# A change to a kernel

A Trainium2 kernel in Tile for eight cores. Each change is traced through the code before it is run; then its result is given, and at the end why.

## The inputs

From the reference program:

~~~python
D_MODEL = 1024
BATCH = 1
SEQ = 512
DEPTH = 2
CHUNK = 64
EPS = 1e-6
N_EVEN = (DEPTH + 1) // 2
N_ODD = DEPTH // 2
A_WIDTH = 512
A_BLOCKS = 8
A_BLOCK = A_WIDTH // A_BLOCKS
CONV_WIDTH = 4
RG_C = 8.0
B_HEADS = 8
B_HEAD_DIM = 64
B_WIDTH = B_HEADS * B_HEAD_DIM
LEFT_CHUNKS = 8
BAND = LEFT_CHUNKS + 1
REL_CLIP = 256
AB_IN = 2 * A_WIDTH + 3 * B_WIDTH
AB_MIX = A_WIDTH + B_WIDTH
C_HEADS = 8
C_DK = 128
C_DV = 128
C_WIDTH = C_HEADS * C_DK
C_IN = 2 * C_HEADS * C_DK + 2 * C_HEADS * C_DV
N_GROUPS = 4
EXPERTS_PER_GROUP = 8
N_EXPERTS = N_GROUPS * EXPERTS_PER_GROUP
TOP_K = 2
D_EXPERT = 512
MOE_BLOCK = 128
kernel_name = "hybrid_rglru_chunkattn_hgrn2_hmoe"
_drawn_inputs = setup_float32
def setup_float32(seed: int = 0) -> dict:
    key = jax.random.key(0)
    ks = jax.random.split(key, 24)
    def nrm(k, shape, scale):
        return jax.random.normal(k, shape, jnp.float32) * scale
    u = jax.random.uniform(ks[11], (N_EVEN, A_WIDTH), jnp.float32, minval=0.9, maxval=0.999)
    log_a = jnp.log(u) / RG_C
    rg_lambda = log_a - jnp.log(-jnp.expm1(log_a))
    return {
        "x": nrm(ks[0], (BATCH, SEQ, D_MODEL), 1.0),
        "norm_mix_g": 1.0 + nrm(ks[1], (DEPTH, D_MODEL), 0.02),
        "norm_ffn_g": 1.0 + nrm(ks[2], (DEPTH, D_MODEL), 0.02),
        "norm_final_g": 1.0 + nrm(ks[3], (D_MODEL,), 0.02),
        "ab_w_in": nrm(ks[4], (N_EVEN, D_MODEL, AB_IN), D_MODEL ** -0.5),
        "ab_conv_w": nrm(ks[5], (N_EVEN, CONV_WIDTH, A_WIDTH), CONV_WIDTH ** -0.5),
        "ab_conv_b": nrm(ks[6], (N_EVEN, A_WIDTH), 0.01),
        "rg_w_a": nrm(ks[7], (N_EVEN, A_BLOCKS, A_BLOCK, A_BLOCK), A_BLOCK ** -0.5),
        "rg_b_a": nrm(ks[8], (N_EVEN, A_WIDTH), 0.01),
        "rg_w_x": nrm(ks[9], (N_EVEN, A_BLOCKS, A_BLOCK, A_BLOCK), A_BLOCK ** -0.5),
        "rg_b_x": nrm(ks[10], (N_EVEN, A_WIDTH), 0.01),
        "rg_lambda": rg_lambda,
        "attn_rel_bias": nrm(ks[12], (N_EVEN, B_HEADS, 2 * REL_CLIP + 1), 0.1),
        "ab_w_out": nrm(ks[13], (N_EVEN, AB_MIX, D_MODEL), AB_MIX ** -0.5),
        "c_w_in": nrm(ks[14], (N_ODD, D_MODEL, C_IN), D_MODEL ** -0.5),
        "c_lb_logits": nrm(ks[15], (N_ODD + 1, C_WIDTH), 0.5),
        "c_norm_g": 1.0 + nrm(ks[16], (N_ODD, C_HEADS * C_DV), 0.02),
        "c_w_out": nrm(ks[17], (N_ODD, C_HEADS * C_DV, D_MODEL), (C_HEADS * C_DV) ** -0.5),
        "moe_router_group": nrm(ks[18], (DEPTH, D_MODEL, N_GROUPS), D_MODEL ** -0.5),
        "moe_router_expert": nrm(ks[19], (DEPTH, D_MODEL, N_EXPERTS), D_MODEL ** -0.5),
        "moe_w_gate": nrm(ks[20], (DEPTH, N_EXPERTS, D_MODEL, D_EXPERT), D_MODEL ** -0.5),
        "moe_w_up": nrm(ks[21], (DEPTH, N_EXPERTS, D_MODEL, D_EXPERT), D_MODEL ** -0.5),
        "moe_w_down": nrm(ks[22], (DEPTH, N_EXPERTS, D_EXPERT, D_MODEL), D_EXPERT ** -0.5),
    }
def setup_float32(seed=0):
    import zlib
    import numpy as np
    out = dict(_drawn_inputs(seed))
    spreads = {}
    factors = {'norm_final_g': 8.991, 'rg_b_a': 22.563, 'rg_b_x': 5.039, 'c_norm_g': 3.296}
    for name, (base, spread) in spreads.items():
        noise = np.random.default_rng([zlib.crc32(name.encode()), seed]).standard_normal(out[name].shape)
        drawn = base * np.exp(spread * noise) if base else spread * noise
        out[name] = __import__('jax').numpy.asarray(drawn.astype(out[name].dtype))
    for name, factor in factors.items():
        out[name] = (out[name] * factor).astype(out[name].dtype)
    return out
def setup_inputs():
    return {k: jnp.asarray(v).astype(jnp.bfloat16) for k, v in setup_float32(0).items()}
~~~

## The kernel

This version passes the check below. Parts that the changes do not touch are left out, as marked.

~~~python
import contextlib
import ml_dtypes
import numpy as np
import concourse.bass as bass
from concourse import mybir
from concourse.kernels.custom_comms import mesh
BF = mybir.dt.bfloat16
F32 = mybir.dt.float32
FR = mybir.dt.float32r
U8 = mybir.dt.uint8
I32 = mybir.dt.int32
ACT = mybir.ActivationFunctionType
OP = mybir.AluOpType
AX = mybir.AxisListType
G = [list(range(8))]
C8 = ("core_a", "core_b", "hbm")
CAP = 64
EPS = 1e-6
OVERFLOW = False
PACE = (2, 4, 0, 0)
def input_shard_spec():
    return {
# ... lines 23 to 40 left out
def const_table():
    p = np.arange(128)[:, None]
    f = np.arange(128)[None, :]
    ident = (p == f)
    anti = (p + f == 127)
    tri = (p < f)
    iota = np.broadcast_to(np.arange(1, CAP + 1)[None, :], (128, CAP))
    causal = ((p % 32) <= np.arange(32)[None, :])
    return np.ascontiguousarray(np.concatenate([ident, anti, tri, causal, iota], axis=1).astype(ml_dtypes.bfloat16))
def kernel(tc, ins, outs):
    with contextlib.ExitStack() as es:
        Kernel(tc, ins, outs, es).run()
class Kernel:
    def __init__(self, tc, ins, outs, es):
        self.tc, self.nc, self.ins, self.out = tc, tc.nc, ins, outs[0]
        self.cp = es.enter_context(tc.sbuf_pool(name="cp", bufs=1))
        self.wp = es.enter_context(tc.sbuf_pool(name="wp", bufs=4))
        self.ps = es.enter_context(tc.psum_pool(name="ps", bufs=8))
    def bank(self, shape, dt=F32):
        return self.ps.tile(shape, dt, name="bank", tag="bank")
    @contextlib.contextmanager
    def exchange(self, *outs):
        with self.tc.collective(replica_groups=G, shared_outs=list(outs), sems=len(outs)) as cc:
            sems = list(cc.sems)
            def send(dst, src, **pattern):
                sem = sems.pop(0)
                inc = cc.remote_dma_broadcast_einops(dst, src, remote_sem=sem, **(pattern or {"repeat": "R p f -> S p R f"}))
                cc.wait_inc(sem, inc, acquire=[dst])
            yield send
    def table(self, name):
        return self.nc.scalar.preload_act_table_set(name)
    def after(self, inst, gate):
        info = mybir.DependencyInfo(mybir.DependencyClass.Sync, mybir.DependencyReason.DATA)
        self.tc.add_manual_dep(inst.ins, gate.ins.name, info, reason="pace")
    def run(self):
        with self.tc.manual_schedule(engines={mybir.EngineType.Activation}):
            self.body()
    def body(self):
        with self.stage("m0"):
            self.load_early()
            self.prep()
            hT = self.mixer0()
            hT = self.project(0, hT)
        with self.stage("e0"):
            hT = self.moe(0, hT)
        with self.stage("m1"):
            hT = self.mixer1(hT)
            hT = self.project(1, hT)
        with self.stage("e1"):
            self.moe(1, hT)
    @contextlib.contextmanager
    def stage(self, name):
        with self.tc.sbuf_pool(name=name, bufs=1, reuse_waits="tile") as self.sp:
            yield
    def load_early(self):
        nc, ins, cp, sp = self.nc, self.ins, self.cp, self.sp
        self.wif = sp.tile([128, 8, 320], FR, name="wif")
        self.xn = sp.tile([128, 4, 1024], BF, name="xn", tag="xn")
        xv = ins["x"][0].rearrange("(t p) d -> p t d", p=128)
        tab = const_table()
        self.cb = cp.tile([128, tab.shape[1]], BF, name="cb")
        nc.scalar.dma_start(out=self.cb[:], in_=nc.inline_tensor(tab, name="cst_tab")[:, :])
        for t in range(4):
            nc.sync.dma_start(out=self.xn[:, t, :], in_=xv[:, t, :])
        self.rowsA = sp.tile([32, 128], BF, name="rowsA")
        nc.vector.memset(self.rowsA[:], 0.0)
        q = nc.scalar
        q.dma_start(out=self.rowsA[0:8, :], in_=ins["norm_mix_g"][0].rearrange("(k p) -> k p", p=128))
        ext = sp.tile([1, 640], BF, name="ext")
        q.dma_start(out=ext[0:1, 0:384], in_=ins["attn_rel_bias"][0, :, 129:513])
        g = nc.gpsimd
        self.spid = nc.sync.partition_id()
        self.vpid = nc.vector.partition_id()
        self.wi = sp.tile([128, 8, 320], BF, name="wi", tag="wi")
        wv = ins["ab_w_in"][0].rearrange("(k p) c -> p k c", p=128)
        for j in range(5):
            nc.sync.dma_start(out=self.wi[:, :, j * 64:(j + 1) * 64], in_=wv[:, :, bass.ds(self.spid * 64 + j * 512, 64)])
        q.dma_start(out=self.rowsA[8:12, 0:64], in_=ins["ab_conv_w"][0])
        q.dma_start(out=self.rowsA[12:13, 0:64], in_=ins["ab_conv_b"][:, :])
# ... lines 120 to 123 left out
        self.wgb = sp.tile([64, 2, 64], BF, name="wgb")
# ... lines 125 to 127 left out
        extd = nc.dram_tensor("extd", [1, 640], BF)
        g.dma_start(out=extd[:, :], in_=ext[:])
        self.toep = sp.tile([128, 512], BF, name="toep")
        src = extd[0:1, 0:512]
        g.dma_start(out=self.toep[:], in_=bass.AP(src.tensor, src.offset, [[1, 128], [1, 512]]))
        self.rowsB = cp.tile([64, 128], BF, name="rowsB")
# ... lines 134 to 138 left out
        self.wr = cp.tile([128, 2, 36], BF, name="wr")
# ... lines 140 to 144 left out
        self.wo = [cp.tile([128, 8, 128], BF, name="wo%d" % l) for l in range(2)]
        self.wc = cp.tile([128, 8, 512], BF, name="wc")
        self.gfin = cp.tile([128, 128], BF, name="gfin")
# ... lines 148 to 156 left out
    def piece(self, dst, src):
        self.pieces.append((dst, src))
    def expert_pieces(self, l):
        ins, wp = self.ins, self.wp
        for e in range(4):
            wg = wp.tile([128, 8, 512], BF, name="wg")
            wu = wp.tile([128, 8, 512], BF, name="wu")
            wd = wp.tile([128, 4, 1024], BF, name="wd")
            for w, name in ((wg, "moe_w_gate"), (wu, "moe_w_up"), (wd, "moe_w_down")):
                v = ins[name][l, e].rearrange("(k p) f -> p k f", p=128)
                n = v.shape[1] // 2
                for h in range(2):
                    self.piece(w[:, h * n:(h + 1) * n, :], v[:, h * n:(h + 1) * n, :])
            self.wexp.append((wg, wu, wd))
    def fetch(self, n, gate=None):
        for _ in range(min(n, len(self.pieces))):
            dst, src = self.pieces.pop(0)
            d = self.nc.sync.dma_start(out=dst, in_=src)
            if gate is not None:
                self.after(d, gate)
    def prep(self):
        nc, cp, sp = self.nc, self.cp, self.sp
        cb = self.cb
        self.table("natural_log_exp_and_others")
        self.idb, self.anti, self.tri, self.iota = cb[:, 0:128], cb[:, 128:256], cb[:, 256:384], cb[:, 416:416 + CAP]
        self.hGh = [cp.tile([128, 8, 256], BF, name="hGh%d" % h) for h in range(2)]
        self.lgG = [cp.tile([128, 8, 74], F32, name="lgG%d" % h) for h in range(2)]
        self.onesb = cp.tile([128, 128], BF, name="onesb")
        nc.vector.memset(self.onesb[:], 1.0)
        self.eps = cp.tile([128, 1], F32, name="eps")
        nc.vector.memset(self.eps[:], EPS)
        self.idf = cp.tile([128, 128], F32, name="idf")
        nc.gpsimd.tensor_copy(self.idf[:], self.idb)
        self.causal_i = cp.tile([128, 32], I32, name="ci")
        nc.gpsimd.tensor_copy(self.causal_i[:], cb[:, 384:416])
        self.va = sp.tile([128, 32], F32, name="va")
    def prep_gates(self):
        nc, sp, va = self.nc, self.sp, self.va
        t = sp.tile([64, 8], F32, name="lamt")
# ... lines 196 to 212 left out
        self.c8 = sp.tile([64, 2], F32, name="c8")
        v.tensor_scalar(self.c8[:, 0:1], t[:, 6:7], 4.0, None, OP.mult)
        v.tensor_scalar(self.c8[:, 1:2], t[:, 6:7], -4.0, None, OP.mult)
        self.hb = sp.tile([128, 1], F32, name="hb")
        v.tensor_scalar(self.hb[:], va[:, 14:15], 0.5, None, OP.mult)
        self.dconv = sp.tile([64, 4, 2, 64], FR, name="dconv")
        for j in range(4):
            v.tensor_scalar(self.dconv[:, j], self.idf[0:64, 0:64].unsqueeze(1).to_broadcast([64, 2, 64]), va[0:64, 8 + j:9 + j], None, OP.mult)
        self.wgr = sp.tile([64, 128], FR, name="wgr")
        v.tensor_copy(self.wgr[:], self.wgb[:].rearrange("p a b -> p (a b)"))
    def prep_late(self):
        nc, cp = self.nc, self.cp
        pv = self.bank([128, 64], BF)
        nc.tensor.transpose(pv[:], self.rowsB[:], self.idb[0:64, 0:64])
        vec = cp.tile([128, 64], F32, name="vec")
        self.vec = vec
        nc.vector.tensor_copy(vec[:], pv[:])
        self.wrf = cp.tile([128, 2, 36], F32, name="wrf")
        for l in range(2):
            nc.vector.tensor_scalar(self.wrf[:, l, :], self.wr[:, l, :], vec[:, bass.ds(self.vpid + 8 * l, 1)], None, OP.mult)
        lt = cp.tile([128, 8], F32, name="lbt")
        nc.vector.tensor_tensor(lt[:, 0:1], vec[:, 25:26], vec[:, 26:27], OP.subtract)
        nc.scalar.activation(lt[:, 1:2], lt[:, 0:1], ACT.Tanh, scale=0.5)
        nc.vector.tensor_scalar(lt[:, 2:3], lt[:, 1:2], -0.25, 0.25, OP.mult, OP.add)
        nc.vector.tensor_scalar(lt[:, 3:4], lt[:, 1:2], 0.25, 0.75, OP.mult, OP.add)
        nc.vector.tensor_scalar(lt[:, 4:5], lt[:, 2:3], -1.0, None, OP.mult)
        self.fb, self.fa, self.nfb = lt[:, 2:3], lt[:, 3:4], lt[:, 4:5]
    def rstd_of(self, ss, n, name):
        nc = self.nc
        o = self.sp.tile([128, n], F32, name="rstd_" + name)
        nc.scalar.activation(o[:], ss, ACT.Ln, scale=1.0 / 1024, bias=self.eps[:])
        nc.scalar.activation(o[:], o[:], ACT.Exp, scale=-0.5)
        return o
    def warm(self, n):
        pw = self.bank([128, 480])
        for _ in range(n):
            self.nc.tensor.matmul(pw[:], lhsT=self.idb, rhs=self.cb[:, 0:480], start=True, stop=True)
    def bcast_rows(self, rstd):
        nc, sp = self.nc, self.sp
        hl = sp.tile([128, 2, 4], BF, name="rhl")
        nc.vector.tensor_copy(hl[:, 0], rstd[:])
        nc.vector.tensor_tensor(hl[:, 1], rstd[:], hl[:, 0], OP.subtract)
        pb = self.bank([128, 512])
        for t in range(4):
            for j in range(2):
                nc.tensor.matmul(pb[:, t * 128:(t + 1) * 128], lhsT=hl[:, j, t:t + 1].to_broadcast([128, 128]), rhs=self.idb,
                                 start=j == 0, stop=j == 1)
        rb = sp.tile([128, 512], F32, name="rb")
        nc.scalar.copy(rb[:], pb[:])
        return rb
    def mixer0(self):
        nc, sp, va = self.nc, self.sp, self.va
        ss = sp.tile([128, 4], F32, name="ss0")
        junk = sp.tile([128, 1024], BF, name="junk", tag="junk")
        xT = sp.tile([128, 8, 512], FR, name="xT")
        for t in range(4):
            nc.scalar.activation(junk[:], self.xn[:, t, :], ACT.Square, accum_out=ss[:, t:t + 1])
            for h in range(2):
                pt = self.bank([128, 4, 128], BF)
                for k in range(4):
                    kk = h * 4 + k
                    nc.tensor.transpose(pt[:, k, :], self.xn[:, t, kk * 128:(kk + 1) * 128], self.idb)
                o = xT[:, h * 4:h * 4 + 4, t * 128:(t + 1) * 128]
                if h and t:
                    nc.scalar.copy(o, pt[:])
                else:
                    nc.vector.tensor_copy(o, pt[:])
        self.warm(9)
        pv = self.bank([128, 32], BF)
        nc.tensor.transpose(pv[:], self.rowsA[:], self.idb[0:32, 0:32])
        nc.vector.tensor_copy(va[:], pv[:])
        rstd = self.rstd_of(ss[:], 4, "a")
        for k in range(8):
            g = va[:, k:k + 1]
            nc.vector.tensor_scalar(self.wif[:, k, :], self.wi[:, k, :], g, None, OP.mult)
        wi = self.wif
        zA = self.bank([128, 512])
        zB = self.bank([128, 512])
        zV = self.bank([64, 512])
        for k in range(8):
            nc.tensor.matmul(zA[:], lhsT=wi[:, k, 0:128], rhs=xT[:, k, :], start=k == 0, stop=k == 7)
        rb = self.bcast_rows(rstd)
        for k in range(8):
            nc.tensor.matmul(zB[:], lhsT=wi[:, k, 128:256], rhs=xT[:, k, :], start=k == 0, stop=k == 7)
        self.prep_gates()
        self.fetch(16)
        xa = sp.tile([64, 515], FR, name="xa", tag="xa")
        nc.gpsimd.memset(xa[:, 0:3].bitcast(F32), 0.0)
        nc.vector.tensor_tensor(xa[:, 3:515], zA[0:64, :], rb[0:64, :], OP.mult)
        self.table("gelu_apprx_tanh_and_others")
        ga = sp.tile([64, 512], F32, name="ga", tag="ga")
        nc.vector.tensor_tensor(ga[:], zA[64:128, :], rb[64:128, :], OP.mult)
        gel = sp.tile([64, 512], F32, name="gel")
# ... lines 306 to 308 left out
            nc.tensor.matmul(pc[:], lhsT=self.dconv[:, j].rearrange("p a b -> p (a b)"), rhs=xa[:, j:j + 512], start=j == 0, stop=j == 3)
        for k in range(8):
            nc.tensor.matmul(zV[:], lhsT=wi[:, k, 256:320], rhs=xT[:, k, :], start=k == 0, stop=k == 7)
        qT = sp.tile([64, 512], FR, name="qT")
        kT = sp.tile([64, 512], FR, name="kT")
        nc.vector.scalar_tensor_tensor(qT[:], zB[0:64, :], 0.125, rb[0:64, :], OP.mult, OP.mult)
        nc.vector.tensor_tensor(kT[:], zB[64:128, :], rb[64:128, :], OP.mult)
        xc = sp.tile([128, 512], FR, name="xc")
        nc.scalar.activation(xc[:], pc[:], ACT.Identity, bias=va[:, 12:13])
        xcf = xc[:].bitcast(F32)
        pr = self.bank([128, 512])
        nc.tensor.matmul(pr[:], lhsT=self.wgr[:], rhs=xc[0:64, :], start=True, stop=True)
        th = sp.tile([128, 512], F32, name="th")
        nc.scalar.activation(th[:], pr[:], ACT.Tanh, scale=0.5, bias=self.hb[:])
        tt = sp.tile([64, 512], F32, name="ttanh", tag="ttanh")
        nc.scalar.activation(tt[:], th[0:64, :], ACT.Tanh, scale=self.c8[:, 1:2], bias=self.c8[:, 1:2])
        self.prep_late()
        self.table("natural_log_exp_and_others")
        td = sp.tile([128, 128], BF, name="td")
        nc.vector.tensor_copy(td[:], self.toep[:, 0:128])
        nc.vector.memset(td[0:64, 0:64], -1e30)
        vT = sp.tile([64, 512], BF, name="vT")
        nc.vector.tensor_tensor(vT[:], zV[:], rb[0:64, :], OP.mult)
        pvt = self.bank([128, 4, 64], BF)
        for t in range(4):
            nc.tensor.transpose(pvt[:, t, :], vT[:, t * 128:(t + 1) * 128], self.idb[0:64, 0:64])
        v = sp.tile([128, 4, 64], BF, name="v")
        nc.vector.tensor_copy(v[:], pvt[:])
        pSs = []
        for t in range(4):
            L = (t + 1) * 128
            pS = self.bank([128, 512])
            nc.tensor.matmul(pS[:, 0:L], lhsT=qT[:, t * 128:L], rhs=kT[:, 0:L], start=True, stop=False, skip_group_check=True)
            for k in range(t + 1):
                tp = td[:] if k == t else self.toep[:, (t - k) * 128:(t - k + 1) * 128]
                nc.tensor.matmul(pS[:, k * 128:(k + 1) * 128], lhsT=tp, rhs=self.anti, start=False, stop=k == t, skip_group_check=True)
            pSs.append(pS)
        a = sp.tile([64, 512], F32, name="a")
        l1 = sp.tile([64, 512], F32, name="l1")
        l2 = sp.tile([64, 512], F32, name="l2", tag="junk")
        ix = sp.tile([64, 512], F32, name="ix", tag="xa")
        hs = sp.tile([64, 512], F32, name="hs", tag="ga")
        mix = [sp.tile([128, 256], BF, name="mixA%d" % h) for h in range(2)]
        P = sp.tile([128, 4, 512], BF, name="P", tag="wi")
        mx = sp.tile([128, 4, 4], F32, name="mx")
        py = self.bank([128, 512])
        for t in range(4):
            nc.vector.tensor_reduce(mx[:, t, 0:1], pSs[t][:, 0:(t + 1) * 128], AX.X, OP.max, negate=True)
        def exp_of(t):
            L = (t + 1) * 128
            nc.scalar.activation(P[:, t, 0:L], pSs[t][:, 0:L], ACT.Exp, bias=mx[:, t, 0:1], accum_out=mx[:, t, 1:2])
        def attend(t):
            L = (t + 1) * 128
            nc.vector.reciprocal(mx[:, t, 2:3], mx[:, t, 1:2])
            nc.vector.tensor_scalar(P[:, t, 0:L], P[:, t, 0:L], mx[:, t, 2:3], None, OP.mult)
            pT = self.bank([128, 4, 128], BF)
            for k in range(t + 1):
                nc.tensor.transpose(pT[:, k, :], P[:, t, k * 128:(k + 1) * 128], self.idb)
            PT = sp.tile([128, 4, 128], BF, name="PT", bufs=2)
            nc.vector.tensor_copy(PT[:, 0:t + 1, :], pT[:, 0:t + 1, :])
            for k in range(t + 1):
                nc.tensor.matmul(py[64:128, t * 128:L], lhsT=v[:, k, :], rhs=PT[:, k, :], start=k == 0, stop=k == t)
# ... lines 371 to 379 left out
        attend(1)
        nc.vector.scalar_tensor_tensor(ix[:], ix[:], 0.5, l1[:], OP.mult, OP.mult)
        exp_of(2)
        exp_of(3)
        for h in range(2):
            sl = slice(h * 256, h * 256 + 256)
            if h == 0:
                nc.vector.tensor_tensor_scan(hs[:, sl], a[:, sl], ix[:, sl], 0.0, OP.mult, OP.add)
            else:
                nc.vector.tensor_tensor_scan(hs[:, sl], a[:, sl], ix[:, sl], hs[:, 255:256], OP.mult, OP.add)
                attend(2)
                attend(3)
            nc.vector.tensor_tensor(mix[h][0:64, :], hs[:, sl], gel[:, sl], OP.mult)
            nc.scalar.copy(mix[h][64:128, :], py[64:128, sl])
        xres = sp.tile([128, 512], F32, name="xres", tag="ttanh")
        nc.gpsimd.tensor_copy(xres[:].unsqueeze(1), xT[:].bitcast(F32)[:, bass.ds(nc.gpsimd.partition_id(), 1), :])
        return mix, xres
    def project(self, l, arg):
        nc, cp = self.nc, self.cp
        mix, res = arg
        both = self.sp.tile([128, 2, 8, 256], BF, name="mixG", tag="xn")
        mixG = [both[:, h] for h in range(2)]
        hp = self.bank([128, 512])
        hT = cp.tile([128, 512], F32, name="hT%d" % l)
        with self.exchange(*mixG) as send:
            for h in range(2):
                send(mixG[h], mix[h][:])
        for h in range(2):
            sl = slice(h * 256, h * 256 + 256)
            for r in range(8):
                i = nc.tensor.matmul(hp[:, sl], lhsT=self.wo[l][:, r, :], rhs=mixG[h][:, r, :], start=r == 0, stop=r == 7)
                if h == 0 and r == 0:
                    self.fetch(2, i)
            nc.vector.tensor_tensor(hT[:, sl], hp[:, sl], res[:, sl], OP.add)
        return hT
    def moe(self, l, hT):
        nc, tc, cp, sp = self.nc, self.tc, self.cp, self.sp
        last = l == 1
        sq = sp.tile([128, 512], BF, name="sq")
        pn = self.bank([128, 512])
        lgG, hGh, rstd = self.lgG, self.hGh, []
        lt = sp.tile([128, 4, 37], F32, name="lt")
        hn = None
        with self.exchange(lgG[0][:], lgG[1][:], hGh[0][:], hGh[1][:]) as send:
            for h in range(2):
                sl = slice(h * 256, h * 256 + 256)
                lg = self.bank([128, 2, 37])
                nc.scalar.activation(sq[:, sl], hT[:, sl], ACT.Square)
                for t in range(2):
                    s2 = slice(h * 256 + t * 128, h * 256 + t * 128 + 128)
                    nc.tensor.matmul(lg[:, t, 0:36], lhsT=hT[:, s2], rhs=self.wrf[:, l, :], start=True, stop=True)
                    nc.tensor.matmul(lg[:, t, 36:37], lhsT=sq[:, s2], rhs=self.onesb[:, 0:1], start=True, stop=True)
                lgs = sp.tile([128, 74], F32, name="lgs%d" % h)
                nc.vector.tensor_copy(lgs[:], lg[:].rearrange("p t c -> p (t c)"))
                send(lgG[h][:], lgs[:])
                for t in range(2):
                    s2 = slice(h * 256 + t * 128, h * 256 + t * 128 + 128)
                    nc.tensor.transpose(pn[:, s2], hT[:, s2], self.idf[:])
            if last:
                hn = cp.tile([128, 512], F32, name="hn32")
                nc.scalar.copy(hn[:], pn[:])
            for h in range(2):
                nc.vector.tensor_reduce(lt[:, 2 * h:2 * h + 2, :].rearrange("p t c -> p (t c)"), lgG[h][:].rearrange("p r c -> p c r"), AX.X, OP.add)
                rs = self.rstd_of(lt[:, 2 * h:2 * h + 2, 36], 2, "m%d" % h)
                rstd.append(rs)
                hb = sp.tile([128, 2, 128], BF, name="hb%d" % h)
                for t in range(2):
                    nc.scalar.activation(hb[:, t, :], pn[:, h * 256 + t * 128:h * 256 + t * 128 + 128], ACT.Copy, scale=rs[:, t:t + 1])
                send(hGh[h][:], hb[:].rearrange("p t d -> p (t d)"))
        s4 = sp.tile([128, 4, 8], F32, name="s4")
        col = lambda j: s4[:, :, j:j + 1]
        gl = lt[:, :, 0:4]
        nc.vector.tensor_reduce(col(0), gl, AX.X, OP.max)
        g4 = sp.tile([128, 4, 4], F32, name="g4")
        nc.vector.tensor_tensor(g4[:], gl, col(0).to_broadcast([128, 4, 4]), OP.subtract)
        oh = sp.tile([128, 4, 4], F32, name="oh")
        nc.vector.tensor_scalar(oh[:], g4[:], 0.0, -1e30, OP.is_lt, OP.mult)
        el = sp.tile([128, 4, 32], F32, name="el")
        nc.vector.tensor_tensor(el[:].rearrange("p t (g e) -> p t g e", g=4),
                                lt[:, :, 4:36].rearrange("p t (g e) -> p t g e", g=4),
                                oh[:].unsqueeze(3).to_broadcast([128, 4, 4, 8]), OP.add)
        nc.vector.tensor_reduce(col(2), el[:], AX.X, OP.max)
        o1 = sp.tile([128, 4, 32], F32, name="o1")
# ... lines 463 to 466 left out
        o2 = sp.tile([128, 4, 32], F32, name="o2")
        nc.vector.tensor_tensor(o2[:], el[:], col(3).to_broadcast([128, 4, 32]), OP.is_equal)
        mine = bass.ds(self.vpid * 4, 4)
        A = sp.tile([128, 4, 4], BF, name="A")
# ... lines 471 to 475 left out
        pos = sp.tile([128, 4, 4], F32, name="pos")
        i = nc.vector.scalar_tensor_tensor(pos[:], pp[:], 1.0, A[:], OP.add, OP.mult)
        self.fetch(30 if last else 8, i)
        S = self.slots(pos, hGh)
# ... lines 480 to 490 left out
        gt = sp.tile([128, 2, 4, 4], F32, name="gt")
# ... lines 492 to 494 left out
        ghl = sp.tile([128, 4, 2, 4], BF, name="ghl")
        nc.vector.tensor_copy(ghl[:, :, 0, :], gt[:, 0])
        nc.vector.tensor_tensor(ghl[:, :, 1, :], gt[:, 0], ghl[:, :, 0, :], OP.subtract)
        Aall = sp.tile([128, 4, 32], BF, name="Aall")
        nc.vector.tensor_tensor(Aall[:], o1[:], o2[:], OP.add)
        pcnt = self.bank([128, 32])
        for t in range(4):
            nc.tensor.matmul(pcnt[:], lhsT=self.onesb[:], rhs=Aall[:, t, :], start=t == 0, stop=t == 3)
        cnt = sp.tile([128, 1], I32, name="cnt")
        nc.vector.tensor_reduce(cnt[:], pcnt[:], AX.X, OP.max)
        xg = self.dispatch(l, S, hGh)
        gs = self.slot_gates(S, ghl)
        PT = self.slots_T(S, U8)
        PTu = sp.tile([128, 8, 1024], U8, name="PTu")
        PTG = sp.tile([128, 8, 1024], BF, name="PTG")
        YG = [sp.tile([128, 8, 128], BF, name="YG%d" % pr) for pr in range(2)]
        self.table("silu_and_others")
        with self.exchange(PTu[:], YG[0][:], YG[1][:]) as send:
            send(PTu[:], PT[:].rearrange("p s t -> p (s t)"))
            for pr in range(2):
                Y = self.experts(l, pr, xg, gs, pace=True)
                send(YG[pr][:], Y[:], rearrange="R P S F -> S P R F")
                if pr == 0:
                    for r in range(8):
                        if r % 2:
                            nc.scalar.copy(PTG[:, r, :], PTu[:, r, :])
                        else:
                            nc.vector.tensor_copy(PTG[:, r, :], PTu[:, r, :])
        self.table("natural_log_exp_and_others")
        if OVERFLOW:
# ... lines 525 to 531 left out
        if not last:
            po = [self.bank([128, 256]) for _ in range(2)]
            h2 = cp.tile([128, 512], F32, name="h2")
            h16 = cp.tile([128, 512], BF, name="h16")
            for s in range(2):
                for h in range(2):
                    sl = slice(h * 256, h * 256 + 256)
                    for r in range(8):
                        mm = nc.tensor.matmul(po[h][:], lhsT=YG[s][:, r, :], rhs=PTG[:, r, s * 512 + h * 256:s * 512 + h * 256 + 256],
                                         start=s == 0 and r == 0, stop=s == 1 and r == 7)
            self.fetch(1, mm)
            for h in range(2):
                sl = slice(h * 256, h * 256 + 256)
                nc.vector.tensor_tensor(h16[:, sl], po[h][:], hT[:, sl], OP.add)
                nc.vector.tensor_tensor(h2[:, sl], po[h][:], hT[:, sl], OP.add)
            return h2, h16
        po = [self.bank([128, 128]) for _ in range(4)]
        for s in range(2):
            for t in range(4):
                for r in range(8):
                    nc.tensor.matmul(po[t][:], lhsT=PTG[:, r, s * 512 + t * 128:s * 512 + (t + 1) * 128],
                                     rhs=YG[s][:, r, :], start=s == 0 and r == 0, stop=s == 1 and r == 7)
        h3 = sp.tile([128, 4, 128], F32, name="h3")
        pay = [sp.tile([128, 130], F32, name="pay%d" % h) for h in range(2)]
        sq3 = sp.tile([128, 4, 128], F32, name="sq3")
        ob = sp.tile([128, 4, 1024], BF, name="ob")
        ov = self.out[0].rearrange("(t p) d -> p t d", p=128)
        payG = [sp.tile([128, 8, 130], F32, name="payG%d" % h) for h in range(2)]
        with self.exchange(payG[0][:], payG[1][:]) as send:
            for h in range(2):
                t2 = slice(2 * h, 2 * h + 2)
                for t in range(2):
                    nc.vector.tensor_tensor(h3[:, 2 * h + t], po[2 * h + t][:], hn[:, h * 256 + t * 128:h * 256 + t * 128 + 128], OP.add)
                    nc.scalar.activation(sq3[:, 2 * h + t], h3[:, 2 * h + t], ACT.Square, accum_out=pay[h][:, 128 + t:129 + t])
                nc.vector.tensor_tensor(pay[h][:, 0:128].bitcast(BF).rearrange("p (t d) -> p t d", t=2), h3[:, t2],
                                        self.gfin[:].unsqueeze(1).to_broadcast([128, 2, 128]), OP.mult)
                send(payG[h][:], pay[h][:])
        for h in range(2):
            st = sp.tile([128, 2], F32, name="st%d" % h)
# ... lines 571 to 580 left out
    def slots(self, pos, hG):
        nc = self.nc
        P = self.sp.tile([128, 4, 4, CAP], BF, name="Pd")
        for t in range(4):
            nc.vector.tensor_tensor(P[:, t], pos[:, t, :].unsqueeze(2).to_broadcast([128, 4, CAP]),
                                    self.iota.unsqueeze(1).to_broadcast([128, 4, CAP]), OP.is_equal)
        return P
    def dispatch(self, l, P, hGh):
        nc = self.nc
        xg = self.sp.tile([128, 8, 4 * CAP], BF, name="xg")
        for k2 in range(4):
            px = self.bank([128, 2, 4 * CAP])
            for j in range(2):
                k = k2 * 2 + j
                for t in range(4):
                    nc.tensor.matmul(px[:, j, :], lhsT=hGh[t // 2][:, k, (t % 2) * 128:(t % 2) * 128 + 128],
                                     rhs=P[:, t].rearrange("p e s -> p (e s)"), start=t == 0, stop=t == 3)
                g = self.vec[:, 8 * l + k:8 * l + k + 1]
                if j == 0:
                    nc.scalar.activation(xg[:, k, :], px[:, j, :], ACT.Copy, scale=g)
                else:
                    nc.vector.tensor_scalar(xg[:, k, :], px[:, j, :], g, None, OP.mult)
        return xg
    def slot_gates(self, P, ghl):
        nc = self.nc
        gs = self.sp.tile([128, 2, 2, 4], F32, name="gs")
        gc = self.sp.tile([128, 2], F32, name="gc")
        pg = self.bank([128, 2, 8])
        w = 2 * CAP
        for pr in range(2):
            for t in range(4):
                nc.tensor.matmul(pg[0:w, pr, :], lhsT=P[:, t, 2 * pr:2 * pr + 2].rearrange("p e s -> p (e s)"),
                                 rhs=ghl[:, t].rearrange("p a e -> p (a e)"), start=t == 0, stop=t == 3)
        nc.vector.tensor_copy(gs[0:w].rearrange("p r a e -> p (r a e)"), pg[0:w].rearrange("p r c -> p (r c)"))
        for pr in range(2):
            for j in range(2):
                sl = slice(CAP * j, CAP * j + CAP)
                e = 2 * pr + j
                nc.vector.tensor_tensor(gc[sl, pr:pr + 1], gs[sl, pr, 0, e:e + 1], gs[sl, pr, 1, e:e + 1], OP.add)
        return gc
    def slots_T(self, P, dt=BF):
        nc = self.nc
        w = 2 * CAP
        PT = self.sp.tile([128, 2, 512], dt, name="PT%d" % (dt == BF))
        if w < 128:
            nc.vector.memset(PT[:], 0.0)
        for s in range(2):
            pt = self.bank([128, 512], BF)
            for t in range(4):
                nc.tensor.transpose(pt[0:w, t * 128:(t + 1) * 128], P[:, t, 2 * s:2 * s + 2].rearrange("p e s -> p (e s)"), self.idb)
            nc.scalar.copy(PT[0:w, s, :], pt[0:w, :])
        return PT
    def experts(self, l, pr, xg, gc, pace=False):
        nc, sp = self.nc, self.sp
        w = 2 * CAP
        Y = sp.tile([128, 8, 128], BF, name="Y", bufs=2)
# ... lines 637 to 639 left out
        for j in range(2):
# ... lines 641 to 643 left out
            sg = sp.tile([128, 4 * CAP], F32, name="sg", bufs=2)
            he = sp.tile([128, 4, CAP], BF, name="he", bufs=4)
# ... lines 646 to 668 left out
    def overflow(self, l, pos, hGh, ghl, res, last):
        nc, tc, sp = self.nc, self.tc, self.sp
        acc = sp.tile([128, 8, 512], BF, name="acc")
        nc.vector.memset(acc[:], 0.0)
        with tc.For_i(0, 512 // CAP - 1):
            nc.vector.tensor_scalar(pos[:], pos[:], float(-CAP), None, OP.add)
            P = self.slots(pos, hGh)
            xg = self.dispatch(l, P, hGh)
            gc = self.slot_gates(P, ghl)
            PT = self.slots_T(P)
# ... lines 679 to 684 left out
        accG = sp.tile([128, 8, 512], BF, name="accG")
# ... lines 686 to 695 left out
    def mixer1(self, arg):
        nc, sp, vec = self.nc, self.sp, self.vec
        hT, h16 = arg
        hGh = self.hGh
        sq = sp.tile([128, 512], BF, name="sq1")
        s1 = sp.tile([128, 4], F32, name="s1")
        sG = self.cp.tile([128, 8, 4], F32, name="sG")
# ... lines 703 to 714 left out
        def project_z(n, j, h):
            for k in range(8):
                i = nc.tensor.matmul(z[n][h][:], lhsT=wc[:, k, j * 128:(j + 1) * 128], rhs=hGh[h][:, k, :], start=k == 0, stop=k == 7)
            return i
        project_z("f", 1, 0)
        project_z("f", 1, 1)
        st = sp.tile([128, 4], F32, name="st1")
        nc.vector.tensor_reduce(st[:], sG[:].rearrange("p r t -> p t r"), AX.X, OP.add)
        rstd = self.rstd_of(st[:], 4, "c")
# ... lines 724 to 732 left out
        tf = sp.tile([128, 512], F32, name="tf")
        zz = sp.tile([128, 512], F32, name="zz", tag="zz")
        sq_ = sp.tile([128, 512], F32, name="silq")
        HALF = [slice(0, 256), slice(256, 512)]
        for h, sl in enumerate(HALF):
            nc.vector.tensor_tensor(tf[:, sl], z["f"][h][:], rb[:, sl], OP.mult)
            nc.scalar.activation(tf[:, sl], tf[:, sl], ACT.Tanh, scale=0.5)
        for h, sl in enumerate(HALF):
# ... lines 741 to 743 left out
        kk = sp.tile([128, 512], F32, name="kk")
        lf = sp.tile([128, 512], F32, name="lf")
        rm = sp.tile([128, 512], F32, name="rm")
        nc.gpsimd.memset(rm[:], 1.0)
        nc.gpsimd.memset(rm[:].rearrange("p (c s) -> p c s", s=32)[:, :, 0:1], 0.0)
        b = sp.tile([128, 16, 32], F32, name="b")
        bf = b[:].rearrange("p c s -> p (c s)")
        d = sp.tile([128, 16, 32], F32, name="d")
        df = d[:].rearrange("p c s -> p (c s)")
        gm = sp.tile([128, 16], F32, name="gm")
        e1 = sp.tile([128, 512], F32, name="e1")
        e2 = sp.tile([128, 512], F32, name="e2")
        qh = sp.tile([128, 512], BF, name="qh")
        kh = sp.tile([128, 512], BF, name="kh")
        v = sp.tile([128, 4, 128], BF, name="v1")
        for h, sl in enumerate(HALF):
# ... lines 760 to 762 left out
        vp = sp.tile([128, 4, 4, 128], BF, name="vp")
        nc.gpsimd.memset(vp[:], 0.0)
        Af = sp.tile([128, 4, 128], BF, name="Af")
# ... lines 766 to 770 left out
        for h, sl in enumerate(HALF):
# ... lines 772 to 788 left out
        sg = sp.tile([128, 512], F32, name="silg")
        zg = sp.tile([128, 512], F32, name="zg", tag="zz")
        for h, sl in enumerate(HALF):
# ... lines 792 to 797 left out
        kn = sp.tile([128, 4, 128], BF, name="kn")
# ... lines 799 to 809 left out
        for t in range(4):
            for r in range(4):
                o = t * 128 + r * 32
                nc.tensor.matmul(pa[32 * r:32 * r + 32, t, :], lhsT=kh[:, o:o + 32], rhs=qh[:, o:o + 32], start=True, stop=True)
        for r in range(4):
            sl = slice(32 * r, 32 * r + 32)
            nc.vector.copy_predicated(Af[sl, :, 32 * r:32 * r + 32], self.causal_i[sl, :].unsqueeze(1).to_broadcast([32, 4, 32]), pa[sl, :, :])
        Vst = sp.tile([128, 16, 128], F32, name="Vst")
        Wst = sp.tile([128, 16, 128], BF, name="Wst")
        nc.vector.tensor_copy(Vst[:, 0, :], pU[0][:, 0, :])
        for c in range(1, 16):
            nc.scalar.activation(Wst[:, c, :], Vst[:, c - 1, :], ACT.Copy, scale=gm[:, c - 1:c])
            if c < 15:
                nc.vector.scalar_tensor_tensor(Vst[:, c, :], Vst[:, c - 1, :], gm[:, c - 1:c], pU[c // 4][:, c % 4, :], OP.mult, OP.add)
        mix = [sp.tile([128, 256], BF, name="mixC%d" % h) for h in range(2)]
        for h in range(2):
            po = self.bank([128, 256])
            for t2 in range(2):
                t = 2 * h + t2
                nc.tensor.matmul(po[:, t2 * 128:(t2 + 1) * 128], lhsT=v[:, t, :], rhs=Af[:, t, :], start=True, stop=False, skip_group_check=True)
                for r in range(4):
                    c = t * 4 + r
                    if c > 0:
                        nc.tensor.matmul(po[:, t2 * 128 + r * 32:t2 * 128 + r * 32 + 32], lhsT=Wst[:, c, :], rhs=qh[:, c * 32:c * 32 + 32],
                                         start=False, stop=r == 3, skip_group_check=True)
            osq = sp.tile([128, 256], BF, name="osq%d" % h)
            nc.scalar.activation(osq[:], po[:], ACT.Square)
            pq = self.bank([128, 256])
            nc.tensor.matmul(pq[:], lhsT=self.onesb[:], rhs=osq[:], start=True, stop=True)
            rl = sp.tile([128, 256], F32, name="rl%d" % h)
            nc.scalar.activation(rl[:], pq[:], ACT.Ln, scale=1.0 / 128, bias=self.eps[:])
            nc.scalar.activation(rl[:], rl[:], ACT.Exp, scale=-0.5)
            osb = sp.tile([128, 256], F32, name="osb%d" % h)
# ... lines 843 to 846 left out
~~~

## The check

Each version is built for the chip and then run in the instruction-level simulator with its race detector on. The run must end, and the outputs must be finite and agree with the reference within bounds. A version can fail by a data race, a semaphore race, a deadlock, NaN or inf, wrong values, a read of memory that it has not written, or a refusal by the build. The simulator fills memory that was never written with NaN and refuses most reads of bytes that still belong to an earlier tile. Tile gives a tile its slot at its first write; tiles of one tag take their slots in the order in which the code first writes them, while other ready work may be reordered; a deadlock over slots is found when the kernel is built. The race detector takes semaphore waits and drains, with what follows from them, as order. Queue order serves between TensorE's matmuls and transposes, except in the row-tile case below; on another engine it does not order a compute instruction's write after an earlier compute instruction's read, whatever the distance. It also counts as data races, when nothing orders them, two engines on one PSUM bank and 32-partition quadrant, reads included; two matmuls from different row tiles of one tiling mode into one bank and quadrant; and two Pool instructions in which different Q7 cores both read or both write the same 16 partitions, the cores being counted from each operand's start partition. A wait on an engine's compute instruction covers its earlier compute instructions. Most reads of SBUF or PSUM bytes last written under another tensor's name are refused, padding included.

## Change 1, to the kernel above

~~~diff
--- before.py
+++ after.py
@@ -79,15 +79,13 @@
         with self.stage("m0"):
             self.load_early()
             self.prep()
-            hT = self.mixer0()
-            hT = self.project(0, hT)
+            mix = self.mixer0()
         with self.stage("e0"):
-            hT = self.moe(0, hT)
+            h = self.moe(0, mix)
         with self.stage("m1"):
-            hT = self.mixer1(hT)
-            hT = self.project(1, hT)
+            mix = self.mixer1(h)
         with self.stage("e1"):
-            self.moe(1, hT)
+            self.moe(1, mix)
     @contextlib.contextmanager
     def stage(self, name):
         with self.tc.sbuf_pool(name=name, bufs=1, reuse_waits="tile") as self.sp:
@@ -95,7 +93,7 @@
     def load_early(self):
         nc, ins, cp, sp = self.nc, self.ins, self.cp, self.sp
         self.wif = sp.tile([128, 8, 320], FR, name="wif")
-        self.xn = sp.tile([128, 4, 1024], BF, name="xn", tag="xn")
+        self.xn = sp.tile([128, 4, 1024], BF, name="xn")
         xv = ins["x"][0].rearrange("(t p) d -> p t d", p=128)
         tab = const_table()
         self.cb = cp.tile([128, tab.shape[1]], BF, name="cb")
@@ -180,6 +178,7 @@
         self.table("natural_log_exp_and_others")
         self.idb, self.anti, self.tri, self.iota = cb[:, 0:128], cb[:, 128:256], cb[:, 256:384], cb[:, 416:416 + CAP]
         self.hGh = [cp.tile([128, 8, 256], BF, name="hGh%d" % h) for h in range(2)]
+        self.mixG = cp.tile([128, 2, 8, 256], BF, name="mixG")
         self.lgG = [cp.tile([128, 8, 74], F32, name="lgG%d" % h) for h in range(2)]
         self.onesb = cp.tile([128, 128], BF, name="onesb")
         nc.vector.memset(self.onesb[:], 1.0)
@@ -239,7 +238,7 @@
         self.fb, self.fa, self.nfb = lt[:, 2:3], lt[:, 3:4], lt[:, 4:5]
     def rstd_of(self, ss, n, name):
         nc = self.nc
-        o = self.sp.tile([128, n], F32, name="rstd_" + name)
+        o = self.cp.tile([128, n], F32, name="rstd_" + name)
         nc.scalar.activation(o[:], ss, ACT.Ln, scale=1.0 / 1024, bias=self.eps[:])
         nc.scalar.activation(o[:], o[:], ACT.Exp, scale=-0.5)
         return o
@@ -277,7 +276,7 @@
                     nc.scalar.copy(o, pt[:])
                 else:
                     nc.vector.tensor_copy(o, pt[:])
-        self.warm(9)
+        self.warm(15)
         pv = self.bank([128, 32], BF)
         nc.tensor.transpose(pv[:], self.rowsA[:], self.idb[0:32, 0:32])
         nc.vector.tensor_copy(va[:], pv[:])
@@ -325,8 +324,9 @@
         self.prep_late()
         self.table("natural_log_exp_and_others")
         td = sp.tile([128, 128], BF, name="td")
-        nc.vector.tensor_copy(td[:], self.toep[:, 0:128])
-        nc.vector.memset(td[0:64, 0:64], -1e30)
+        nc.gpsimd.memset(td[0:64, 0:64], -1e30)
+        nc.scalar.copy(td[0:64, 64:128], self.toep[0:64, 64:128])
+        nc.scalar.copy(td[64:128, :], self.toep[64:128, 0:128])
         vT = sp.tile([64, 512], BF, name="vT")
         nc.vector.tensor_tensor(vT[:], zV[:], rb[0:64, :], OP.mult)
         pvt = self.bank([128, 4, 64], BF)
@@ -348,7 +348,7 @@
         l2 = sp.tile([64, 512], F32, name="l2", tag="junk")
         ix = sp.tile([64, 512], F32, name="ix", tag="xa")
         hs = sp.tile([64, 512], F32, name="hs", tag="ga")
-        mix = [sp.tile([128, 256], BF, name="mixA%d" % h) for h in range(2)]
+        mix = [self.cp.tile([128, 256], BF, name="mix%d" % h) for h in range(2)]
         P = sp.tile([128, 4, 512], BF, name="P", tag="wi")
         mx = sp.tile([128, 4, 4], F32, name="mx")
         py = self.bank([128, 512])
@@ -391,61 +391,58 @@
                 attend(3)
             nc.vector.tensor_tensor(mix[h][0:64, :], hs[:, sl], gel[:, sl], OP.mult)
             nc.scalar.copy(mix[h][64:128, :], py[64:128, sl])
-        xres = sp.tile([128, 512], F32, name="xres", tag="ttanh")
+        xres = self.cp.tile([128, 512], F32, name="xres")
         nc.gpsimd.tensor_copy(xres[:].unsqueeze(1), xT[:].bitcast(F32)[:, bass.ds(nc.gpsimd.partition_id(), 1), :])
         return mix, xres
-    def project(self, l, arg):
-        nc, cp = self.nc, self.cp
+    def moe(self, l, arg):
+        nc, tc, cp, sp = self.nc, self.tc, self.cp, self.sp
+        last = l == 1
         mix, res = arg
-        both = self.sp.tile([128, 2, 8, 256], BF, name="mixG", tag="xn")
-        mixG = [both[:, h] for h in range(2)]
-        hp = self.bank([128, 512])
+        hp = [self.bank([128, 256]) for _ in range(2)]
         hT = cp.tile([128, 512], F32, name="hT%d" % l)
+        mixG = [self.mixG[:, h] for h in range(2)]
+        sq = cp.tile([128, 512], BF, name="sq")
+        lgG, hGh, rstd = self.lgG, self.hGh, []
+        lt = cp.tile([128, 4, 37], F32, name="lt")
+        lgs = [cp.tile([128, 74], F32, name="lgs%d" % h) for h in range(2)]
+        hb = [cp.tile([128, 2, 128], BF, name="hb%d" % h) for h in range(2)]
+        hn = cp.tile([128, 512], F32, name="hn32") if last else None
+        PEV = {mybir.EngineType.PE, mybir.EngineType.DVE}
         with self.exchange(*mixG) as send:
             for h in range(2):
                 send(mixG[h], mix[h][:])
-        for h in range(2):
-            sl = slice(h * 256, h * 256 + 256)
-            for r in range(8):
-                i = nc.tensor.matmul(hp[:, sl], lhsT=self.wo[l][:, r, :], rhs=mixG[h][:, r, :], start=r == 0, stop=r == 7)
-                if h == 0 and r == 0:
-                    self.fetch(2, i)
-            nc.vector.tensor_tensor(hT[:, sl], hp[:, sl], res[:, sl], OP.add)
-        return hT
-    def moe(self, l, hT):
-        nc, tc, cp, sp = self.nc, self.tc, self.cp, self.sp
-        last = l == 1
-        sq = sp.tile([128, 512], BF, name="sq")
-        pn = self.bank([128, 512])
-        lgG, hGh, rstd = self.lgG, self.hGh, []
-        lt = sp.tile([128, 4, 37], F32, name="lt")
-        hn = None
-        with self.exchange(lgG[0][:], lgG[1][:], hGh[0][:], hGh[1][:]) as send:
+        with tc.manual_schedule(engines=PEV), self.exchange(lgG[0][:], lgG[1][:], hGh[0][:], hGh[1][:]) as send:
             for h in range(2):
                 sl = slice(h * 256, h * 256 + 256)
+                for r in range(8):
+                    i = nc.tensor.matmul(hp[h][:], lhsT=self.wo[l][:, r, :], rhs=mixG[h][:, r, :], start=r == 0, stop=r == 7)
+                    if h == 0 and r == 0:
+                        self.fetch(2, i)
+                nc.vector.tensor_tensor(hT[:, sl], hp[h][:], res[:, sl], OP.add)
                 lg = self.bank([128, 2, 37])
                 nc.scalar.activation(sq[:, sl], hT[:, sl], ACT.Square)
                 for t in range(2):
                     s2 = slice(h * 256 + t * 128, h * 256 + t * 128 + 128)
                     nc.tensor.matmul(lg[:, t, 0:36], lhsT=hT[:, s2], rhs=self.wrf[:, l, :], start=True, stop=True)
-                    nc.tensor.matmul(lg[:, t, 36:37], lhsT=sq[:, s2], rhs=self.onesb[:, 0:1], start=True, stop=True)
-                lgs = sp.tile([128, 74], F32, name="lgs%d" % h)
-                nc.vector.tensor_copy(lgs[:], lg[:].rearrange("p t c -> p (t c)"))
-                send(lgG[h][:], lgs[:])
                 for t in range(2):
                     s2 = slice(h * 256 + t * 128, h * 256 + t * 128 + 128)
-                    nc.tensor.transpose(pn[:, s2], hT[:, s2], self.idf[:])
-            if last:
-                hn = cp.tile([128, 512], F32, name="hn32")
-                nc.scalar.copy(hn[:], pn[:])
+                    nc.tensor.matmul(lg[:, t, 36:37], lhsT=sq[:, s2], rhs=self.onesb[:, 0:1], start=True, stop=True)
+                nc.vector.tensor_copy(lgs[h][:], lg[:].rearrange("p t c -> p (t c)"))
+                send(lgG[h][:], lgs[h][:])
+            pn = self.bank([128, 512])
+            for t in range(4):
+                s2 = slice(t * 128, t * 128 + 128)
+                nc.tensor.transpose(pn[:, s2], hT[:, s2], self.idf[:])
+            self.warm(14)
             for h in range(2):
                 nc.vector.tensor_reduce(lt[:, 2 * h:2 * h + 2, :].rearrange("p t c -> p (t c)"), lgG[h][:].rearrange("p r c -> p c r"), AX.X, OP.add)
                 rs = self.rstd_of(lt[:, 2 * h:2 * h + 2, 36], 2, "m%d" % h)
                 rstd.append(rs)
-                hb = sp.tile([128, 2, 128], BF, name="hb%d" % h)
                 for t in range(2):
-                    nc.scalar.activation(hb[:, t, :], pn[:, h * 256 + t * 128:h * 256 + t * 128 + 128], ACT.Copy, scale=rs[:, t:t + 1])
-                send(hGh[h][:], hb[:].rearrange("p t d -> p (t d)"))
+                    nc.scalar.activation(hb[h][:, t, :], pn[:, h * 256 + t * 128:h * 256 + t * 128 + 128], ACT.Copy, scale=rs[:, t:t + 1])
+                send(hGh[h][:], hb[h][:].rearrange("p t d -> p (t d)"))
+            if last:
+                nc.scalar.copy(hn[:], pn[:])
         s4 = sp.tile([128, 4, 8], F32, name="s4")
         col = lambda j: s4[:, :, j:j + 1]
         gl = lt[:, :, 0:4]
@@ -821,7 +818,7 @@
             nc.scalar.activation(Wst[:, c, :], Vst[:, c - 1, :], ACT.Copy, scale=gm[:, c - 1:c])
             if c < 15:
                 nc.vector.scalar_tensor_tensor(Vst[:, c, :], Vst[:, c - 1, :], gm[:, c - 1:c], pU[c // 4][:, c % 4, :], OP.mult, OP.add)
-        mix = [sp.tile([128, 256], BF, name="mixC%d" % h) for h in range(2)]
+        mix = [self.cp.tile([128, 256], BF, name="mix%d" % h) for h in range(2)]
         for h in range(2):
             po = self.bank([128, 256])
             for t2 in range(2):
~~~

### Trace

1. The hunks, in order.
 - body: `project` goes, and `moe` takes `(mix, res)`.
 - `xn` loses its shared tag. `mixG` [128,2,8,256] BF becomes a `cp` tile.
 - `rstd_of` allocates in `cp`. `warm(9)` becomes `warm(15)`.
 - `td` is built by one Pool memset and two ScalarE copies.
 - `mix0`/`mix1` and `xres` move to `cp`. `xres` no longer uses tag `ttanh`.
 - `moe`: `hp` is two banks. `sq`, `lt`, `lgs`, `hb` move to `cp`. PE and DVE are manually scheduled, there is a `warm(14)`, and `hn` is copied after the sends.
 - mixer1's `mix` moves to `cp`.

2. `td`. The memset covers rows 0-63, columns 0-63. The copies cover rows 0-63, columns 64-127, and rows 64-127, columns 0-127. Together that is all 128x128 bytes with no overlap. The reader is `tp = td[:] if k == t`. Source and destination start partitions are 0/0 and 64/64. Pool touches SBUF only. Every byte has a writer under the name `td`, so this closes.

3. Is `mixG` safe to write in layer 1 while layer 0 still reads it? It is one tile, written through `exchange(*mixG)` with a semaphore per half, and the wait carries `acquire=[dst]`. The layer 0 readers are the `hp` matmuls. Their results feed `hT`, `lgs` and the exchange of `lgG`, on which everything later on each core rests, the second `mix` included. Layer 1's sends therefore come after all of those reads on every peer. Both `mixG` halves are fully written: 8 ranks x 256 columns each.

4. Data moved from stage to `cp`: who writes it first? `mix[h][0:64]` is written by DVE and `[64:128]` by ScalarE. `xres` is written by Pool and read in `hT` as `res[:, sl]`. `sq[:, sl]` is written by Square before `lhsT=sq[:, s2]`. `lgs[h]` is copied from all 74 columns of `lg`, which the 36-wide and 1-wide matmuls fill per t. `lt` halves are written by the reduces before `gl`. Nothing is read unwritten.

5. PSUM. Live in `moe`: `hp` 2, `lg` 2, `pn` 1, the warm bank 1, so six of eight. PE writes `hp[1]` for h=1 and DVE reads `hp[0]` for h=0: different banks. `pn` is written by four transposes, then read by ScalarE only. `lg` has `start=True` on disjoint columns, and no group accumulates after another's clear: all are single matmuls. No conflict appears.

6. Can program order on PE and DVE block? PE order: `hp[0]`, `lg[0]`, `hp[1]`, `lg[1]`, transposes, warm. DVE: `hT` half 0, `lgs[0]`, `hT` half 1, `lgs[1]`, reduces. `lg[0]` column 36 needs Square 0, which needs `hT` half 0, which needs `hp[0]`. Each wait points to an earlier line. ScalarE order is Square 0, Square 1, then Ln/Exp/Copy, then `hn`. No cycle. `fetch(2, i)` gates SP DMAs on a PE matmul, which does not wait on these weights.

7. Names reused in `cp` with bufs=1: `mix0`/`mix1`, `sq`, `lt`, `lgs0`/`lgs1`, `hb0`/`hb1`, `rstd_m0`/`rstd_m1`. Each second first-write is in layer 1, after every printed use of the first copy. The parameter table is named `lbt`, so it does not share with `lt`.

8. Space, per partition. `cp` gains `mixG` 8192, `xres` 2048, `mix` 1024, `sq` 1024, `lt` 608, `lgs` 640, `hb` 1024, and rstd tiles about 128: about 14.7 KB. This is not small, so a sum is due.

9. `wp`: three names x 4 x 8192 = 98304.
 `cp` before: `cb` 960, `hGh` 8192, `lgG` 4736, `onesb` 256, `idf` 512, `ci` 128, `rowsB` 128, `wr` 160, `wo` 4096, `wc` 8192, `gfin` 256, `vec` 256, `wrf` 288, `hT0`/`hT1` 4096, `h2` 2048, `h16` 1024, `hn32` 2048, `sG` 128, small ones about 64: about 37570. After: about 52260.

10. Stage `m0`, printed tiles: `wif` 10240, `xn` 8192, `rowsA` 256, `ext` 1280, `wi` 5120, `wgb` 256, `toep` 1024, `va` 128, `dconv` 2048, `wgr` 512, `xT` 16384, junk 2048, `rb` 2048, `xa` 2080, `ga` 2048, `gel` 2048, `qT`/`kT`/`xc`/`th`/`ttanh` 10240, `td` 256, `vT` 1024, `v` 512, `a`/`l1` 4096, `PT` 2048: 73888. Before the change, `mix` adds 1024.
 Before: 98304 + 37570 + 74912 = 210786. After: 98304 + 52260 + 73888 = 224452.

11. Limit. The Trainium skill's SBUF page gives 224 KiB active less 16 KiB of DMA descriptor scratch, about 208 KiB usable, which is 212992. The before total fits by about 2 KB; the after total is over by about 11 KB. Dropping the tag on `xn` costs nothing by itself, since `xn` keeps its 8192, but `mixG` no longer rides in them. `xres` likewise leaves the 2048 of `ttanh`.

12. Could later `cp` tiles stay out of `m0`'s account? Stage `e1` tests this, since by then every `cp` tile has been used. Printed: routing tiles about 2464, `Pd` 2048, `xg` 4096, `PT0` 1024, `PTu` 8192, `PTG` 16384, `YG` 4096, `Y` 4096, `sg` 2048, `he` 2048, `h3` 2048, `sq3` 2048, `pay` 1088, `payG` 8320, `ob` 8192: 68192. After: 98304 + 52260 + 68192 = 218756, again over 212992. Before, with `sq`, `lt`, `lgs`, `hb` in the stage, about 207.4 KB, which fits. Left-out tiles (experts, final lines) can only add.

13. Left-out lines of mixer1 return `mix` and the residual, and are not judged.

14. Weighing. Ordering, coverage and banks close; the riskiest new access is the second write of `mixG`, closed by the `lgG` exchange that depends on its reads. The space total closes in neither `m0` nor `e1`. It is met at build time, on every schedule. The remaining doubt is how exactly the builder holds to the 16 KiB reserve, since 224452 lies below the raw 229376. The forecast is a refusal for lack of SBUF space.

Verdict before the run: the build refuses it (chance of passing: 36 in 100).

### Result

The version was refused by the build.

~~~text
ValueError: Not enough space for pool "m0" with 72.375 kb per partition, max_allocated=0 in MemoryType.SB. There was 60.625 kb per partition left
Pool allocated at kernel.py:91
~~~

## Trying a fix

Steps 8 to 12 found this: `m0` wants 72.375 kb, `cp` and `wp` leave 60.625, 12032 bytes short. A repair must also spare `m1` and `e1`. One `cp` slot can serve `xn`, `mixG`, `PTu` and `Vst`; `xres`/`hn32` and `hT0`/`hT1` can pair.

~~~diff
--- before.py
+++ after.py
@@ -94,5 +94,5 @@
         nc, ins, cp, sp = self.nc, self.ins, self.cp, self.sp
         self.wif = sp.tile([128, 8, 320], FR, name="wif")
-        self.xn = sp.tile([128, 4, 1024], BF, name="xn")
+        self.xn = cp.tile([128, 4, 1024], BF, name="xn", tag="mixG")
         xv = ins["x"][0].rearrange("(t p) d -> p t d", p=128)
         tab = const_table()
@@ -179,5 +179,4 @@
         self.idb, self.anti, self.tri, self.iota = cb[:, 0:128], cb[:, 128:256], cb[:, 256:384], cb[:, 416:416 + CAP]
         self.hGh = [cp.tile([128, 8, 256], BF, name="hGh%d" % h) for h in range(2)]
-        self.mixG = cp.tile([128, 2, 8, 256], BF, name="mixG")
         self.lgG = [cp.tile([128, 8, 74], F32, name="lgG%d" % h) for h in range(2)]
         self.onesb = cp.tile([128, 128], BF, name="onesb")
@@ -392,5 +391,5 @@
             nc.vector.tensor_tensor(mix[h][0:64, :], hs[:, sl], gel[:, sl], OP.mult)
             nc.scalar.copy(mix[h][64:128, :], py[64:128, sl])
-        xres = self.cp.tile([128, 512], F32, name="xres")
+        xres = self.cp.tile([128, 512], F32, name="xres", tag="hn32")
         nc.gpsimd.tensor_copy(xres[:].unsqueeze(1), xT[:].bitcast(F32)[:, bass.ds(nc.gpsimd.partition_id(), 1), :])
         return mix, xres
@@ -400,6 +399,7 @@
         mix, res = arg
         hp = [self.bank([128, 256]) for _ in range(2)]
-        hT = cp.tile([128, 512], F32, name="hT%d" % l)
-        mixG = [self.mixG[:, h] for h in range(2)]
+        hT = cp.tile([128, 512], F32, name="hT%d" % l, tag="hT")
+        both = cp.tile([128, 2, 8, 256], BF, name="mixG", tag="mixG")
+        mixG = [both[:, h] for h in range(2)]
         sq = cp.tile([128, 512], BF, name="sq")
         lgG, hGh, rstd = self.lgG, self.hGh, []
@@ -407,5 +407,5 @@
         lgs = [cp.tile([128, 74], F32, name="lgs%d" % h) for h in range(2)]
         hb = [cp.tile([128, 2, 128], BF, name="hb%d" % h) for h in range(2)]
-        hn = cp.tile([128, 512], F32, name="hn32") if last else None
+        hn = cp.tile([128, 512], F32, name="hn32", tag="hn32") if last else None
         PEV = {mybir.EngineType.PE, mybir.EngineType.DVE}
         with self.exchange(*mixG) as send:
@@ -503,5 +503,5 @@
         gs = self.slot_gates(S, ghl)
         PT = self.slots_T(S, U8)
-        PTu = sp.tile([128, 8, 1024], U8, name="PTu")
+        PTu = cp.tile([128, 8, 1024], U8, name="PTu", tag="mixG")
         PTG = sp.tile([128, 8, 1024], BF, name="PTG")
         YG = [sp.tile([128, 8, 128], BF, name="YG%d" % pr) for pr in range(2)]
@@ -812,5 +812,5 @@
             sl = slice(32 * r, 32 * r + 32)
             nc.vector.copy_predicated(Af[sl, :, 32 * r:32 * r + 32], self.causal_i[sl, :].unsqueeze(1).to_broadcast([32, 4, 32]), pa[sl, :, :])
-        Vst = sp.tile([128, 16, 128], F32, name="Vst")
+        Vst = self.cp.tile([128, 16, 128], F32, name="Vst", tag="mixG")
         Wst = sp.tile([128, 16, 128], BF, name="Wst")
         nc.vector.tensor_copy(Vst[:, 0, :], pU[0][:, 0, :])
~~~

`cp` falls by 4096, leaving 66176 bytes; `m0` falls by 8192 to 65920, so it fits by 256. `e0`, `e1` and `m1` each lose 8192 as well. The tenants of the shared slot follow one another: `xn`, `mixG`, `PTu`, `Vst`, `mixG`, `PTu`, each read out before the next. The risks are the narrow margin, left-out tiles or readers, and a race or deadlock in the rewritten exchange that the refusal hid. Chance of passing: 72 in 100.

The patched version passed the check.

The pass confirms that all four stages now fit beside `cp` and `wp`, and that the shared slots bring no race or deadlock in the simulator; the patched version was not run on a chip. It cures the fault for the check. It gives up memory of its own for `mixG`: layer 1's exchange must follow the reads of `Vst`. The margin in `m0` is 256 bytes, and no hunk was tested alone. The figures 72.375 and 60.625 kb are the message's; steps 8 to 12 found the overflow with sums of their own.

## Why change 1 failed

A pool must fit in what the pools still open leave, and `cp` is charged to every stage for all its tiles, including those first written later. The message bears this out, with the SBUF page's 208 KiB as the limit. Before the change, `tag="xn"` and `tag="ttanh"` gave `mixG` and `xres` no bytes of their own in `m0`, so that stage fitted by 1664 bytes.

On a chip. The build refuses this version, so no program exists and nothing reaches a chip.

The trace in hindsight. The forecast was right. Steps 8 to 11 decided it: growth in `cp`, then the `m0` sum.

Step 9, "`rowsB` 128": [64, 128] in bf16 is 256 bytes. With it the printed `cp` tiles come to 52384 after the change. Step 10, "73888", leaves out the printed `ss0`, `lamt`, `c8`, `hb`, `rhl` and `mx`. At 32-byte padding they are 224 bytes, and 74112 is exactly the message's figure. Step 12's 68192 leaves out the printed `st0` and `st1`, 64 bytes padded, so the sum is 68256. Step 2's "128x128 bytes" should be elements: `td` is bf16, two bytes each. None of these slips changes the verdict.

The result settles step 14's doubt about the 16 KiB reserve: against 229376 bytes the pool would have fitted.

Step 12's second overflow, in `e1`, was not run. The printed tiles, 68256 bytes against 62080 left, support it. The patched version removes it: with `PTu` in the shared slot the printed tiles are 60064, against 66176 left. Step 13 rests on left-out lines and judges nothing.

To carry over. When tiles move from a per-stage pool to one open for the whole kernel and share no slot there, add their bytes to every stage. When a tile loses a shared tag, add the bytes that it no longer shares to the pool that holds it. Then compare the sum of the open pools in each stage with 208 KiB per partition, small padded tiles included.
